# A change to a kernel

A Trainium2 kernel in raw Bass. Each change is traced through the code before it is run; then its result is given, and at the end why.

## The inputs

From the reference program:

~~~python
D_MODEL = 1024
BATCH = 1
SEQ = 512
DEPTH = 2
BLOCK = 128
EPS = 1e-6
HEAD_DIM = 64
SB_HEADS = 8
SW_HEADS = 8
SW_KV_HEADS = 2
SW_GROUP = SW_HEADS // SW_KV_HEADS
WINDOW = 128
SB_WIDTH = SB_HEADS * HEAD_DIM
SW_Q_WIDTH = SW_HEADS * HEAD_DIM
SW_KV_WIDTH = SW_KV_HEADS * HEAD_DIM
EVEN_SPLITS = [SB_WIDTH, SB_WIDTH, SB_WIDTH, SW_Q_WIDTH, SW_KV_WIDTH, SW_KV_WIDTH]
EVEN_IN_WIDTH = sum(EVEN_SPLITS)
EVEN_OUT_WIDTH = SB_WIDTH + SW_Q_WIDTH
REL_BUCKETS = 32
REL_MAX_DIST = 128
MLA_HEADS = 16
MLA_NOPE_DIM = 64
MLA_ROPE_DIM = 32
MLA_V_DIM = 64
MLA_Q_RANK = 384
MLA_KV_RANK = 256
MLA_DOWN_WIDTH = MLA_Q_RANK + MLA_KV_RANK + MLA_ROPE_DIM
ROPE_THETA = 10000.0
FFN_HIDDEN = -(-8 * D_MODEL // (3 * 256)) * 256
N_EVEN = (DEPTH + 1) // 2
N_ODD = DEPTH // 2
F32 = jnp.float32
DEPTH_2 = 1
MIX_DIM = D_MODEL
RWKV_HEADS = 8
RWKV_HEAD_DIM = 64
RWKV_DIM = RWKV_HEADS * RWKV_HEAD_DIM
LORA_W = 64
LORA_A = 64
LORA_G = 128
DIFF_HEADS = 4
DIFF_HEAD_DIM = 64
Q_BLOCK = 128
def setup_inputs(seed=0):
    out = dict(first_inputs(seed))
    for name, value in second_inputs(seed + 1).items():
        if name != "x":
            out[name + "_2"] = value
    return out
def setup_inputs(seed=0):
    import zlib
    import numpy as np
    out = dict(_drawn_inputs(seed))
    spreads = {}
    factors = {'even_sinks': 2.958,
     'mla_q_norm': 8.0,
     'mla_kv_norm': 7.014,
     'k_k_2': 8.0,
     'ln_x_b_2': 5.959,
     'lambda_q1_2': 4.301,
     'lambda_k1_2': 4.157,
     'lambda_q2_2': 5.789,
     'conv_b_2': 3.486}
    for name, (base, spread) in spreads.items():
        noise = np.random.default_rng([zlib.crc32(name.encode()), seed]).standard_normal(out[name].shape)
        drawn = base * np.exp(spread * noise) if base else spread * noise
        out[name] = __import__('jax').numpy.asarray(drawn.astype(out[name].dtype))
    for name, factor in factors.items():
        out[name] = (out[name] * factor).astype(out[name].dtype)
    return out
~~~

## The kernel

This version passes the check below. Parts that the changes do not touch are left out, as marked.

~~~python
from contextlib import ExitStack
import math
import numpy as np
import concourse.bass as bass
from concourse import mybir
F32 = mybir.dt.float32
F32R = mybir.dt.float32r
BF16 = mybir.dt.bfloat16
I32 = mybir.dt.int32
ACT = mybir.ActivationFunctionType
ALU = mybir.AluOpType
AX = mybir.AxisListType
P = 128
SEQ = 512
D = 1024
KT = D // P
ST = SEQ // P
# ... lines 18 to 20 left out
EPS = 1e-6
# ... lines 22 to 24 left out
CH = 64
NCH = SEQ // CH
LAM_INIT = 0.8 - 0.6
BL = 32
UW = 2048
CONST_COLS = {}
# ... lines 31 to 33 left out
    cols = []
# ... lines 35 to 37 left out
        at = sum(c.shape[1] for c in cols)
# ... lines 39 to 82 left out
VECTORS = [("attn_norm", 16), ("ffn_norm", 16), ("final_norm", 8), ("ln_attn_pre_2", 8), ("ln_attn_post_2", 8),
# ... lines 84 to 87 left out
def units_of(stages, d):
# ... lines 89 to 100 left out
    for s in stages:
# ... lines 102 to 119 left out
        if s == "mix2":
# ... lines 121 to 123 left out
            linear("mix_out", d["w_out_2"][0], D)
        if s == "ffn2":
            ffn(s, d["w_up_2"][0][:, 0:HID], d["w_up_2"][0][:, HID:2 * HID], d["w_down_2"][0])
    first = {}
# ... lines 128 to 135 stand in the diff
SPLIT_NORMS = ("even", "ffn0", "mla", "q", "kv", "ffn1", "pre", "fpre")
SQUARES = {"pre": 16}
LIN_TILES = {"even": 8 + 8 + 4 + 1 + 4 + 8, "mla": 6 + 2 * (8 + 4 + 4) + 8, "mix2": 8 + 8 + 14 + 8}
def build(nc, d, out, scratch, stages):
    units, first = units_of(stages, d)
    NU = len(units)
    norm_use, sq_base, split_base, n_sq, n_split = {}, {}, {}, 0, 0
    square_of = []
    for n, (name, tiles) in enumerate(NORMS):
        norm_use[name], sq_base[name], split_base[name] = n, n_sq, n_split
# ... lines 146 to 156 left out
    with ExitStack() as ctx:
        def sb(name, shape, dt=F32):
            return ctx.enter_context(nc.sbuf_tensor(name, shape, dt))
        def sem(name):
            return ctx.enter_context(nc.semaphore(name))
        bank = [ctx.enter_context(nc.psum_tensor(f"bank{i}", [P, 512], F32)) for i in range(8)]
        nconst = d["const_cols"].shape[1]
        con = sb("con", [P, nconst])
        X = sb("X", [P, KT, SEQ])
        with nc.sbuf_tensor("under_split", [P, 2 * KT * SEQ], F32) as under_split:
            pass
        XH = sb("XH", [P, KT, SEQ], F32R)
        XL = sb("XL", [P, KT, SEQ], F32R)
        w_raw = sb("w_raw", [P, 2, UW])
# ... lines 171 to 176 left out
        small = sb("small", [P, 200])
        ARENA = 101 * 256
        with nc.sbuf_tensor("under_arena", [P, ARENA], F32R) as under_arena:
            pass
        arena = sb("arena", [P, ARENA])
        def C(name):
            at, n = CONST_COLS[name]
            return con[:, at:at + n]
        ident = C("ident")
        taken = [0]
# ... lines 187 to 197 left out
        vcol, vat = {}, 0
# ... lines 199 to 203 left out
        w_loaded = [sem("w_loaded0"), sem("w_loaded1")]
        w_hi_ready = sem("w_hi_ready")
        w_lo_ready = sem("w_lo_ready")
# ... lines 207 to 210 left out
        side_loaded = sem("side_loaded")
        turned = sem("turned")
        turned_out = sem("turned_out")
# ... lines 214 to 220 left out
        stored = sem("stored")
# ... lines 222 to 224 left out
        sq_ready = sem("sq_ready")
        sq_used = sem("sq_used")
        sq_mixed = sem("sq_mixed")
        ss_ready = sem("ss_ready")
        ss_first = sem("ss_first")
        rstd_ready = sem("rstd_ready")
# ... lines 231 to 235 left out
        norm_lo = sem("norm_lo")
        xh_free = sem("xh_free")
# ... lines 238 to 244 stand in the diff
        g_ready = sem("g_ready")
        u_ready = sem("u_ready")
# ... lines 247 to 252 left out
        down_ready = sem("down_ready")
# ... lines 254 to 284 left out
        pos_loaded = sem("pos_loaded")
        rope_arg = sem("rope_arg")
# ... lines 287 to 293 stand in the diff
        sub_rstd = sem("sub_rstd")
        krope_ready = sem("krope_ready")
# ... lines 296 to 343 left out
        rw_yc = sem("rw_yc")
# ... lines 345 to 348 left out
        gn_out = sem("gn_out")
        gn_hi = sem("gn_hi")
        gn_lo = sem("gn_lo")
        taken[0] = 0
        NS = region(1024, 2, 512)
        NTMP = region(1024, 2, 512)
        rstd = region(512)
        squares = arena[:, 0:1536].rearrange("p (a b) -> p a b", b=512)
        sq_acc = arena[:, 1536:2048]
        base0 = taken[0]
        taken[0] = base0
        xtok = region(4096, ST, D)
        vrow = region(3 * P, 3, P)
        taken[0] = base0
        Pb = region(3 * 512, 3, 512)
        PTb = region(2 * 512, 2, 512)
        base1 = taken[0]
# ... lines 366 to 379 left out
        key_blocks = (kTa, arena[:, base0:base0 + 2048].rearrange("p (a b) -> p a b", b=SEQ))
        neg = under_arena[:, base0 + 2048:base0 + 2048 + 2 * P].rearrange("p (a b) -> p a b", b=P)
        sp_high = (sb_at, 0)
        sp_low = ((sb_at + 1280, sb_at + 1280 + 512), (sb_at + 2560, 1280))
        taken[0] = base0
        hid = region(HT * SEQ, HT, SEQ)
# ... lines 386 to 394 stand in the diff
        kc = region(8 * SEQ, 8, SEQ)
        vm = region(ST * 512, ST, 512)
        otok_m = region(ST * D, ST, D)
# ... lines 398 to 403 left out
        taken[0] = base1
# ... lines 405 to 416 left out
        lamv = posb
# ... lines 418 to 424 left out
        taken[0] = base0
# ... lines 426 to 436 left out
        taken[0] = base2
# ... lines 438 to 452 left out
        taken[0] = base0
# ... lines 454 to 457 left out
        taken[0] = base0
# ... lines 459 to 469 left out
        wrinv = small[:, 188:196].rearrange("p (k i) -> p k i", i=4)
        lam = small[:, 44:48]
        ssd = small[:, 138:154]
        mu1 = small[:, 56:70]
        ka1 = small[:, 70:74]
        tabx = small[0:33, 48:56]
# ... lines 476 to 481 stand in the diff
        qs = small[:, 180:184]
        nqs = small[:, 184:188]
# ... lines 484 to 490 left out
        def V3(i, c, tap, half):
            at = c0 + 44 * tap + 22 * half + c
            return vec[:, bass.ds(i * 2 + at, 1)]
        def VB(i, c, half):
            at = vcol["conv_b_2"] + 22 * half + c
# ... lines 496 to 501 left out
        for half in range(2):
# ... lines 503 to 543 left out
        def wv(u, n, kt):
            return [w[:, u % 2, 0:kt * n].rearrange("p (t n) -> p t n", n=n) for w in (w_hi, w_lo)]
        down_base = {s: KT * i for i, s in enumerate(ffn_order)}
        def out_tiles(s):
            return lin_base[s] + LIN_TILES[s] - KT
        def tile_at(name, p):
            return ORDER.get(name, range(KT))[p]
        def x_ready(name, p):
# ... lines 552 to 560 stand in the diff
        xh_freed = {"ffn0": 0, "mla": 7, "ffn1": 14}
        def sq_count(name):
            return SQUARES.get(name, tiles_of[name])
        def all_summed(name):
            return summed(sq_base[name] + sq_count(name) - (name == "post"))
        LAST_POST = sq_base["post"] + KT - 1
        def summed(j):
            return j - (j > LAST_POST)
# ... lines 569 to 574 left out
        def tok_units(stage):
            return [u for u in range(NU) if units[u][0] == stage]
        MLA_TURNS = {2: 0, 5: 1, 8: 2, 11: 3, 14: 4, 17: 5, 21: 6}
        def banded_keys(n):
            pair, i = divmod(n, 4)
# ... lines 580 to 587 left out
        def side(h):
            return slice(CH * h, CH * (h + 1))
        def quarter(q):
# ... lines 591 to 596 stand in the diff
        VAR, GATE = (4, 5), (6, 7)
# ... lines 598 to 603 stand in the diff
        SBSET = ((4, 5, 6), (0, 1, 2))
        SBOUT = (7, 3)
# ... lines 606 to 608 left out
        def _(sp):
            sp.dma_start(con[:, 0:2 * P], d["const_cols"][:, 0:2 * P]).then_inc(setup_loaded, 16)
            sp.dma_start(vrow[:, :, :], d["vec_rows"].rearrange("(a p) n -> p a n", p=P)).then_inc(setup_loaded, 16)
# ... lines 612 to 648 left out
            while u < NU:
# ... lines 650 to 659 left out
                elif stage.startswith("ffn"):
# ... lines 661 to 663 left out
                    with sp.Fori(1, 5) as i:
                        for c in range(2):
                            sp.wait_ge(w_lo_ready, i * 2 + (u + c - 1))
                            src = down[bass.ds(i * (4 * P) + c * 2 * P, 2 * P), :]
# ... lines 668 to 670 left out
                else:
                    if u == first["mix_out"]:
                        inverse_blocks()
# ... lines 674 to 684 stand in the diff
            def link(ins):
                links[0] += 1
                ins.then_inc(pool_link, 1)
                pool.wait_ge(pool_link, links[0])
            def sum_squares(name):
                for k in range(tiles_of[name] - (name == "post")):
                    j = sq_base[name] + k
                    pool.wait_ge(sq_ready, j + 1)
                    if k == 0:
                        if norm_use[name]:
                            pool.wait_ge(ss_ready, norm_use[name])
                            pool.wait_ge(sq_used, summed(j))
                        pool.tensor_copy(sq_acc, squares[:, j % 3, :]).then_inc(sq_used, 1)
                    else:
                        pool.wait_ge(sq_used, summed(j))
                        pool.tensor_tensor(sq_acc, sq_acc, squares[:, j % 3, :], ALU.add).then_inc(sq_used, 1)
# ... lines 701 to 705 left out
            for parity in range(2):
                rows = slice(64 - 64 * parity, 128 - 64 * parity)
# ... lines 708 to 713 left out
            for h in range(8):
                src = bass.AP(scratch.tensor, scratch.offset + 384 * h, [[1, P], [1, 256]])
                pool.dma_start(winrev[:, h, :], src).then_inc(bias_back, 16)
            for s in stages:
                if s == "ffn0":
                    pool.wait_ge(sb_olo, 4)
                    pool.dma_start(posb.bitcast(I32), d["positions"].broadcast_to([P, SEQ])).then_inc(pos_loaded, 16)
# ... lines 721 to 730 stand in the diff
                    sum_squares("kv")
                    pool.wait_ge(sq_used, all_summed("kv"))
                    for half in range(2):
                        for h in range(8):
# ... lines 735 to 737 left out
                            pool.tensor_tensor(qc[64:96, h, :], qc[64:96, h, :], rtmp[64:96, h % 2, :],
                                               ALU.add).then_inc(rope_done, 1)
# ... lines 740 to 826 left out
        def _(act):
            links = [0]
            def link(ins):
                links[0] += 1
                ins.then_inc(act_link, 1)
                act.wait_ge(act_link, links[0])
            def exp_and_log():
                act.preload_act_table_set("natural_log_exp_and_others")
            def split(u):
                if u >= NU:
                    return
                act.wait_ge(w_loaded[u % 2], 16 * (u // 2 + 1))
                if u >= 2:
                    act.wait_ge(w_used, u - 1)
                for to, frm in split_pieces(u, w_raw, w_hi):
                    last = act.activation(to, frm, ACT.Copy)
                last.then_inc(w_hi_ready, 1)
            def square(j, src, scale):
                if j >= 3:
                    act.wait_ge(sq_used, summed(j - 2))
# ... lines 847 to 856 stand in the diff
                act.wait_ge(*x_ready(name, p))
                act.activation(XH[:, k, :], X[:, k, :], ACT.Copy, scale=gain_of(name, k)).then_inc(norm_hi, 1)
            def feed(name):
# ... lines 860 to 869 stand in the diff
                groups, g0, h0 = A["list"], A["g0"], A["h0"]
                def evacuate(n):
                    g = g0 + n
                    h, gi, tiles = groups[n]
                    lo, hi = tiles[0][3], tiles[-1][3] + P * tiles[-1][2]
# ... lines 875 to 877 left out
                    act.activation(PTb[:, g % 2, lo:hi], bank[3 + g % 2][:, lo:hi], ACT.Copy).then_inc(at_pt, 1)
                for n, (h, gi, tiles) in enumerate(groups):
# ... lines 880 to 885 left out
                    src = bank[g % 3]
                    for i, k0, nk, c in tiles:
                        last = act.activation(Pb[:, g % 3, c:c + P * nk], src[:, c:c + P * nk], ACT.Exp,
                                              bias=negm[:, hh % 2, i:i + 1],
# ... lines 890 to 997 left out
            def ffn(s):
# ... lines 999 to 1001 left out
                def up_high(i):
                    act.wait_ge(w_loaded[(u0 + 1) % 2], i * 16 + 16 * ((u0 + 1) // 2 + 1))
                    act.wait_ge(w_used, i * 2 + u0)
                    act.activation(w_hi[:, (u0 + 1) % 2, :], w_raw[:, (u0 + 1) % 2, :], ACT.Copy).then_inc(w_hi_ready, 1)
                def body(i):
                    for c in range(2):
# ... lines 1008 to 1012 left out
                        else:
                            act.wait_ge(hid_done, i * 2 + h0)
                            act.activation(cv[:, c, :], raw_u[:, c, :], ACT.Identity, scale=V3(i, c, 2, 0),
                                           bias=VB(i, c, 0)).then_inc(cv_act, 1)
                    act.wait_ge(w_loaded[u0 % 2], i * 16 + 16 * (u0 // 2 + 2))
                    act.wait_ge(w_used, i * 2 + (u0 + 1))
                    act.activation(w_hi[:, u0 % 2, :], w_raw[:, u0 % 2, :], ACT.Copy).then_inc(w_hi_ready, 1)
                    if s == "ffn2":
                        for c in range(2):
                            act.wait_ge(u_out, i * 2 + (h0 + c + 1))
                            act.activation(cv[:, 2 + c, :], raw_u[:, 2 + c, :], ACT.Identity, scale=V3(i, c, 2, 1),
                                           bias=VB(i, c, 1)).then_inc(cv_act, 1)
# ... lines 1025 to 1032 stand in the diff
                    body(i)
                act.wait_ge(hid_done, h0 + 2)
                ffn_hidden_split(s, u0, 0)
                up_high(HT // 2 - 1)
# ... lines 1037 to 1042 left out
                with act.Fori(0, 4) as i:
                    for c in range(2):
                        slot = (u0 + c) % 2
# ... lines 1046 to 1048 left out
                        for e in range(2):
                            act.activation(XH[:, 2 * c + e:2 * c + e + 1, :],
                                           hid[:, bass.ds(i * 4 + (4 + 2 * c + e), 1), :], ACT.Copy).then_inc(hs_hi, 1)
# ... lines 1052 to 1055 left out
                if s == "ffn1":
                    act.wait_ge(lam_prod, 1)
                    act.activation(lam[:, 0:2], lam[:, 0:2], ACT.Exp).then_inc(lam_exp, 1)
                split(u0 + 10)
# ... lines 1060 to 1072 stand in the diff
            def mla():
                L = lin_base["mla"]
                down = tok_units("mla_down")
                feed("mla")
# ... lines 1077 to 1122 left out
            def mix2():
# ... lines 1124 to 1129 left out
                    k = tile_at("pre", p)
# ... lines 1131 to 1205 left out
                def token_major(c):
                    for i, to in enumerate((Vtok[:, c % 2, :, :], AAtok, KKtok)):
                        act.wait_ge(rw_turn, 3 * c + i + 1)
                        if c >= 1:
                            if i == 0 and c >= 2:
                                act.wait_ge(rw_y, c - 1)
                            if i == 1:
                                act.wait_ge(rw_s, c)
                        act.activation(to, pairs(bank[(6, 4, 5)[i]][:, :]), ACT.Copy).then_inc(rw_tok, 1)
# ... lines 1215 to 1250 left out
                def group_rstd(t):
# ... lines 1252 to 1254 left out
                    link(act.activation(XiT[:, t % 2, :], bank[VAR[t % 2]][:, :], ACT.Ln, scale=1.0 / 64,
                                        bias=epsb[:, 3:4]))
# ... lines 1257 to 1260 left out
                act.wait_ge(rw_yc, NCH)
# ... lines 1262 to 1269 left out
                group_high(3)
                for u in tok_units("mix_out"):
# ... lines 1272 to 1277 stand in the diff
            act.wait_ge(turned_out, 1)
            for s in stages:
                {"even": even, "mla": mla, "mix2": mix2}.get(s, lambda: ffn(s))()
        @block.vector
        def _(dve):
            links = [0]
            def link(ins):
                links[0] += 1
                ins.then_inc(dve_link, 1)
                dve.wait_ge(dve_link, links[0])
# ... lines 1288 to 1302 left out
            def attention(name, between=lambda n: None):
                A = ATT[name]
# ... lines 1305 to 1322 left out
                        dve.tensor_scalar(negm[:, hh % 2, i0:i1 + 1], rowmax[:, hh % 2, i0:i1 + 1], -A["scale"], None,
                                          ALU.mult).then_inc(at_m, 1)
# ... lines 1325 to 1545 left out
            def ffn(s):
# ... lines 1547 to 1549 left out
                def up_low(i):
                    dve.wait_ge(w_hi_ready, i * 2 + (u0 + 2))
                    a = (u0 + 1) % 2
                    dve.tensor_tensor(w_lo[:, a, :], w_raw[:, a, :], w_hi[:, a, :].bitcast(F32),
                                      ALU.subtract).then_inc(w_lo_ready, 1)
                def body(i):
# ... lines 1556 to 1572 left out
                    for c in range(2):
                        dve.wait_ge(u_ready, i * 2 + (h0 + c + 1))
                        to = ut if s != "ffn2" else raw_u[:, 2:4, :]
                        dve.tensor_tensor(to[:, c, :], bank[2 + c][:, :], rstd, ALU.mult).then_inc(u_out, 1)
# ... lines 1577 to 1579 left out
                    for c in range(2):
                        dve.wait_ge(silu_done, i * 2 + (h0 + c + 1))
                        if s != "ffn2":
                            dve.wait_ge(u_out, i * 2 + (h0 + c + 1))
                            other = ut[:, c, :]
                        else:
                            dve.wait_ge(cv_done, i * 4 + (3 + c))
# ... lines 1587 to 1593 stand in the diff
                    up_low(i)
                    body(i)
                hidden_split(0)
                up_low(HT // 2 - 1)
# ... lines 1598 to 1602 left out
                with dve.Fori(0, 4) as i:
                    for c in range(2):
                        slot = (u0 + c) % 2
# ... lines 1606 to 1627 left out
                for p in range(KT):
                    n = DOWN_ORDER[s][p]
                    dve.wait_ge(down_ready, down_base[s] + p + 1)
                    dve.tensor_tensor(X[:, n, :], X[:, n, :], bank[p][:, :], ALU.add).then_inc(down_added, 1)
# ... lines 1632 to 1634 left out
            def add_normed():
                dve.wait_ge(rstd_ready, norm_use["post"] + 1)
                dve.wait_ge(first_normed, KT)
                for k in range(KT):
                    dve.scalar_tensor_tensor(Y2[:, k, :], Y2[:, k, :], gain_of("post", k), rstd,
                                             ALU.mult, ALU.mult).then_inc(scaled_out, 1)
                    dve.wait_ge(scaled_out, k + 1)
# ... lines 1642 to 1668 stand in the diff
                                         ALU.mult, ALU.add).then_inc(cv_one, 1)
                dve.wait_ge(cv_one, i * 4 + (t + 1))
# ... lines 1671 to 1677 stand in the diff
                link(dve.tensor_tensor(t[:, 1, :], v[:, 2, :], v[:, 3, :], ALU.mult))
                dve.tensor_reduce(lam[:, 0:2], t, AX.X, ALU.add).then_inc(lam_prod, 1)
            def rope_table():
                rot = C("rotary")
# ... lines 1682 to 1773 left out
            def mix2():
# ... lines 1775 to 1863 left out
                for u in tok_units("mix_out"):
                    split(u + 1)
                    for t in range(2):
                        n = 2 * (u - first["mix_out"]) + t
# ... lines 1868 to 1873 stand in the diff
                    dve.wait_ge(sq_ready, j + 1)
                    dve.wait_ge(sq_used, summed(j))
                    if k == 0:
                        dve.tensor_copy(sq_acc2, squares[:, j % 3, :]).then_inc(sq_used, 1)
                    else:
                        dve.tensor_tensor(sq_acc2, sq_acc2, squares[:, j % 3, :], ALU.add).then_inc(sq_used, 1)
            def shifted(j, acts):
                dve.wait_ge(lin_act, acts)
                to = rwkv_tile(j)
                dve.scalar_tensor_tensor(to[:, 1:SEQ], shift[:, j % 3, 0:SEQ - 1], V("mu_shift_2", j),
                                         to[:, 1:SEQ], ALU.mult, ALU.add).then_inc(shift_in, 1)
# ... lines 1885 to 1997 left out
        def _(pe):
            def mean_squares(name):
                if norm_use[name]:
                    pe.wait_ge(rstd_ready, norm_use[name])
                pe.wait_ge(sq_used, all_summed(name))
                pe.matmul(bank[7][:, :], C("ones"), sq_acc, start=True, stop=True).then_inc(ss_ready, 1)
# ... lines 2004 to 2068 left out
            def tick(u, at=6):
                pe.matmul(bank[at][:, 0:2], identR[:, :], identR[:, 0:2], start=True, stop=True).then_inc(w_used, 1)
            def attention(name, between=lambda n: None):
                A = ATT[name]
# ... lines 2073 to 2301 left out
            def ffn(s):
                name = s if s != "ffn2" else "fpre"
                u0, h0 = first[s + "_up"], hid_base[s]
                def first_pair():
                    pe.wait_ge(w_lo_ready, u0 + 1)
                    hi, lo = wv(u0, 256, KT)
                    for k in range(KT):
                        pe.wait_ge(norm_lo, split_base[name] + k + 1)
                        for c in range(2):
                            for j, (w, x) in enumerate(((hi, XH), (hi, XL), (lo, XH))):
                                m = pe.matmul(bank[4 + c][:, :], w[:, k, P * c:P * (c + 1)], x[:, k, :],
                                              start=(k == 0 and j == 0), stop=(k == KT - 1 and j == 2))
                            if k == KT - 1:
# ... lines 2315 to 2320 stand in the diff
                        b = (4, 2)[part] + c
                        if c == 0:
                            if part == 0:
# ... lines 2324 to 2330 stand in the diff
                            for j, (w, x) in enumerate(((hi, XH), (hi, XL), (lo, XH))):
# ... lines 2332 to 2356 stand in the diff
                def first_down():
                    hi, lo = wv(u0, D, 2)
                    pe.wait_ge(w_lo_ready, u0 + 1)
                    pe.wait_ge(hs_lo, h0 + 2)
                    for c in range(2):
# ... lines 2362 to 2370 stand in the diff
                def ready_at(j):
                    def wait():
                        pe.wait_ge(w_lo_ready, u0 + j + 1)
# ... lines 2374 to 2402 stand in the diff
                    pe.wait_ge(ot_lo, ot_base["mla"] + t)
                for i in range(ST):
                    m = pe.transpose(bank[7][:, P * i:P * (i + 1)], otok_m[:, i, P * t:P * (t + 1)], ident)
                m.then_inc(ot_turned, 1)
            def mla():
                L = lin_base["mla"]
                pe.wait_ge(down_added, down_base["ffn0"] + 4)
# ... lines 2410 to 2468 left out
            def mix2():
# ... lines 2470 to 2519 left out
                rwkv_chunks()
                group_norm(L)
# ... lines 2522 to 2529 stand in the diff
                if t == 2:
                    pe.wait_ge(rw_max, 4)
                if t == 3:
                    pe.wait_ge(rw_vc, 1)
                pe.matmul(bank[CENTRE[t]][:, :], C("half_ones"), vv[:, t, :], start=True, stop=True).then_inc(rw_vm, 1)
            def lora_up():
                pe.wait_ge(rw_lora, 1)
                pe.wait_ge(wup_loaded, 48)
                for n in range(8):
                    t, part = divmod(n, 2)
# ... lines 2540 to 2709 left out
def kernel(**inputs):
# ... lines 2711 to 2714 left out
    rows = [np.asarray(inputs[n]).reshape(-1, P) for n, _ in VECTORS]
# ... lines 2716 to 2725 left out
    scratch = nc.dram_tensor("bias_rows", (8, 384), F32, kind="Internal").ap()
    build(nc, d, out, scratch, STAGES)
    return run(nc, [feeds], core_ids=[0]).results[0]["out"]
~~~

## The check

Each version is built for the chip and then run in the instruction-level simulator with its race detector on. The run must end, and the outputs must be finite and agree with the reference within bounds. A version can fail by a data race, a semaphore race, a deadlock, NaN or inf, wrong values, a read of memory that it has not written, or a refusal by the build. The simulator fills memory that was never written with NaN and refuses most reads of bytes that still belong to an earlier tile.

## Change 1, to the kernel above

~~~diff
--- before.py
+++ after.py
@@ -128,8 +128,7 @@
     for n, (name, _) in enumerate(units):
         first.setdefault(name, n)
     return units, first
-NORMS = [("even", 8), ("ffn0", 8), ("mla", 8), ("q", 3), ("kv", 2), ("ffn1", 8), ("pre", 8), ("post", 8), ("fpre", 8),
-         ("fpost", 8)]
+NORMS = [("even", 8), ("ffn0", 8), ("mla", 8), ("q", 3), ("kv", 2), ("ffn1", 8), ("pre", 8), ("post", 8), ("fpre", 8)]
 AFTER_DOWN = (2, 3, 4, 5, 6, 7, 0, 1)
 ORDER = {"mla": AFTER_DOWN, "pre": AFTER_DOWN}
 DOWN_ORDER = {"ffn0": AFTER_DOWN, "ffn1": AFTER_DOWN, "ffn2": tuple(range(8))}
@@ -238,7 +237,8 @@
         first_normed = sem("first_normed")
         normed_out = sem("normed_out")
         scaled_out = sem("scaled_out")
-        f_kept = sem("f_kept")
+        out_mean = sem("out_mean")
+        out_added = sem("out_added")
         lin_ready = sem("lin_ready")
         lin_act = sem("lin_act")
         lin_free = sem("lin_free")
@@ -287,7 +287,6 @@
         rope_ready = sem("rope_ready")
         rope_done = sem("rope_done")
         alibi_loaded = sem("alibi_loaded")
-        lam_loaded = sem("lam_loaded")
         lam_prod = sem("lam_prod")
         lam_exp = sem("lam_exp")
         sub_sum = sem("sub_sum")
@@ -386,9 +385,13 @@
         sg = region(2 * 512, 2, 512)
         cv = region(4 * 512, 4, 512)
         gp, ut = cv[:, 0:2, :], cv[:, 2:4, :]
+        fin_at = taken[0]
         Y2 = region(KT * SEQ, KT, SEQ)
         raw_u = region(4 * 512, 4, 512)
         early_at = (taken[0], taken[0] + 3 * 512)
+        own_hi, own_lo = (under_arena[:, base1 + UW * i:base1 + UW * (i + 1)] for i in range(2))
+        gain_row = arena[:, fin_at:fin_at + D]
+        fin = arena[:, fin_at + D:fin_at + D + ST * D].rearrange("p (a n) -> p a n", n=D)
         early_hi, early_lo = (under_arena[:, at:at + 1024].rearrange("p (a b) -> p a b", b=512) for at in early_at)
         taken[0] = base1
         qc = region(8 * SEQ, 8, SEQ)
@@ -476,6 +479,10 @@
         epsb = small[:, 154:158]
         subg = small[:, 158:159]
         eps2 = small[:, 159:160]
+        fsq = small[:, 74:82]
+        fmean = small[:, 82:86]
+        frstd = small[:, 86:90]
+        junk = [cv[:, i, :] for i in range(4)] + [sg[:, i, :] for i in range(2)] + [squares[:, i, :] for i in range(2)]
         gain12 = small[:, 160:168]
         gain1c = small[:, 168:176]
         rcol = small[:, 176:180]
@@ -552,9 +559,9 @@
             return {"even": (turned_out, 1 + p + 1), "ffn0": (lin_free, out_tiles("even") + p + 1),
                     "mla": (down_added, down_base["ffn0"] + p + 1), "ffn1": (lin_free, out_tiles("mla") + p + 1),
                     "pre": (down_added, down_base["ffn1"] + p + 1), "post": (lin_free, out_tiles("mix2") + p + 1),
-                    "fpre": (normed_out, p + 1), "fpost": (down_ready, down_base["ffn2"] + p + 1)}[name]
+                    "fpre": (normed_out, p + 1)}[name]
         GAIN = {"even": ("attn_norm", 0), "ffn0": ("ffn_norm", 0), "mla": ("attn_norm", 8), "ffn1": ("ffn_norm", 8),
-                "fpre": ("ln_ffn_pre_2", 0), "post": ("ln_attn_post_2", 0), "fpost": ("ln_ffn_post_2", 0),
+                "fpre": ("ln_ffn_pre_2", 0), "post": ("ln_attn_post_2", 0),
                 "q": ("mla_q_norm", 0), "kv": ("mla_kv_norm", 0)}
         def gain_of(name, k):
             return gain12[:, k:k + 1] if name == "pre" else V(GAIN[name][0], GAIN[name][1] + k)
@@ -591,6 +598,10 @@
             return slice(BL * q, BL * (q + 1))
         def pairs(x):
             return x.rearrange("p (a b) -> p a b", a=4)
+        def feature_blocks(x):
+            return x.rearrange("p (a b) -> p a b", b=P)
+        def token_major(half, t):
+            return X[:, 4 * half:4 * half + 4, P * t:P * (t + 1)]
         def XT(c):
             return XTbd[c // 4][:, 4 * (c % 4):4 * (c % 4) + 4, :]
         inv = nc.dram_tensor("inverse_blocks", (3, P, BL * BL), F32, kind="Internal").ap()
@@ -598,6 +609,7 @@
         CENTRE = (4, 5, 7, 4)
         ABANK = (7, 5, 7, 6)
         PRE = (4, 5, 7, 4, 5, 7, 4, 5)
+        TURN_BANK = (0, 1, 0, 1, 0, 1, 6, 7)
         EVEN_TURNS = ((0, 7), (2, 7), (1, 7), (3, 4))
         SBOFF = {0: 0, 1: 512, 3: 896, 2: 1024}
         SBANK = {0: (0, 0), 1: (1, 0), 3: (1, 384), 2: (2, 0)}
@@ -674,11 +686,13 @@
                         sp.wait_ge(rw_al, NCH)
                     load_plain(u)
                     u += 1
-            for k in range(KT):
-                sp.wait_ge(turned_out, 9 + k + 1)
-                sp.dma_start(out[0].rearrange("(a p) n -> p a n", p=P)[:, :, P * k:P * (k + 1)],
-                             xtok[:, :, P * k:P * (k + 1)]).then_inc(stored, 16)
-            sp.wait_ge(stored, 16 * KT)
+            for t in range(ST):
+                rows = slice(P * t, P * (t + 1))
+                sp.wait_ge(normed_out, KT + t + 1)
+                sp.dma_start(out[0][rows, 512:D], fin[:, t, 512:D]).then_inc(stored, 16)
+                sp.wait_ge(out_added, t + 1)
+                sp.dma_start(out[0][rows, 0:512], fin[:, t, 0:512]).then_inc(stored, 16)
+            sp.wait_ge(stored, 16 * 2 * ST)
         @block.gpsimd
         def _(pool):
             links = [0]
@@ -721,10 +735,17 @@
                 if s in ("ffn0", "ffn1"):
                     sum_squares(s)
                     if s == "ffn1":
-                        pool.dma_start(lamv[:, 0:256], d["lambdas"].broadcast_to([P, 256])).then_inc(lam_loaded, 16)
+                        pool.dma_start(lamv[:, 0:256], d["lambdas"].broadcast_to([P, 256])).then_inc(side_loaded, 16)
                 if s == "ffn2":
                     sum_squares("post")
-                    sum_squares("fpre")
+                    at = vcol["ln_ffn_post_2"]
+                    gains = d["vec_rows"][at:at + KT, :].rearrange("a p -> (a p)").unsqueeze(0)
+                    pool.wait_ge(normed_out, KT)
+                    pool.dma_start(gain_row, gains.broadcast_to([P, D])).then_inc(side_loaded, 16)
+                    for t in range(ST):
+                        o = feature_blocks(fin[:, t, 0:512])
+                        pool.wait_ge(scaled_out, KT + 2 * t + 1)
+                        pool.tensor_tensor(o, o, token_major(0, t), ALU.add).then_inc(out_added, 1)
                 if s == "mla":
                     sum_squares("mla")
                     sum_squares("q")
@@ -847,10 +868,7 @@
                 act.activation(squares[:, j % 3, :], src, ACT.Square, scale=scale).then_inc(sq_ready, 1)
             def mean_square(name, p):
                 act.wait_ge(*x_ready(name, p))
-                src = {"post": Y2[:, p, :], "fpost": bank[p][:, :]}.get(name, X[:, tile_at(name, p), :])
-                if name == "fpost" and p == 0:
-                    act.wait_ge(f_kept, 1)
-                    src = Y2[:, 0, :]
+                src = Y2[:, p, :] if name == "post" else X[:, tile_at(name, p), :]
                 square(sq_base[name] + p, src, 1.0 / 32)
             def high(name, p):
                 k = tile_at(name, p)
@@ -860,10 +878,21 @@
                 for p in range(KT):
                     high(name, p)
                     mean_square(name, p)
+                    if name == "fpre" and p >= 5:
+                        turned_kept(p - 5)
+                if name == "fpre":
+                    turned_kept(3)
+            def turned_kept(k):
+                act.wait_ge(turned, 9 + k + 1)
+                act.activation(X[:, k, :], bank[TURN_BANK[k]][:, :], ACT.Copy).then_inc(turned_out, 1)
+            def own_split(u):
+                act.wait_ge(w_loaded[u % 2], 16 * (u // 2 + 1))
+                act.wait_ge(gn_out, 4)
+                act.wait_ge(rw_yc, NCH)
+                act.activation(own_hi, w_raw[:, u % 2, :], ACT.Copy).then_inc(w_hi_ready, 1)
             def reciprocal_root(name, to=rstd, eps=epsb[:, 0:1]):
                 act.wait_ge(ss_ready, norm_use[name] + 1)
-                src = bank[0 if name == "fpost" else 7]
-                link(act.activation(to, src[:, :], ACT.Ln, bias=eps))
+                link(act.activation(to, bank[7][:, :], ACT.Ln, bias=eps))
                 act.activation(to, to, ACT.Exp, scale=-0.5).then_inc(rstd_ready, 1)
             def attention(name, between=lambda n: None):
                 A = ATT[name]
@@ -1025,8 +1054,12 @@
                         for c in range(2):
                             act.wait_ge(cv_done, i * 4 + (c + 1))
                             act.activation(sg[:, c, :], cv[:, c, :], ACT.Gelu_apprx_tanh).then_inc(silu_done, 1)
-                up_high(0)
+                if s != "ffn2":
+                    up_high(0)
                 reciprocal_root(s if s != "ffn2" else "fpre")
+                if s == "ffn2":
+                    for k in range(4, KT):
+                        turned_kept(k)
                 body(0)
                 with act.Fori(1, HT // 2 - 1) as i:
                     up_high(i)
@@ -1060,13 +1093,15 @@
                 ffn_hidden_split(s, u0, 10)
                 split(u0 + 11)
                 if s == "ffn2":
-                    for k in range(KT):
-                        mean_square("fpost", k)
-                    reciprocal_root("fpost")
-                    for k in range(KT):
-                        act.wait_ge(turned, 9 + k + 1)
-                        act.activation(xtok[:, :, P * k:P * (k + 1)], bank[k][:, :].rearrange("p (a n) -> p a n", n=P),
-                                       ACT.Copy).then_inc(turned_out, 1)
+                    for t in range(ST):
+                        for n in range(2):
+                            i = 2 * t + n
+                            act.wait_ge(down_ready, down_base["ffn2"] + i + 1)
+                            act.activation(junk[i], bank[i][:, :], ACT.Square, scale=1.0 / 32,
+                                           accum_out=fsq[:, i:i + 1]).then_inc(sq_ready, 1)
+                        act.wait_ge(out_mean, t + 1)
+                        link(act.activation(frstd[:, t:t + 1], fmean[:, t:t + 1], ACT.Ln))
+                        act.activation(frstd[:, t:t + 1], frstd[:, t:t + 1], ACT.Exp, scale=-0.5).then_inc(rstd_ready, 1)
             def head_pair_high(t):
                 act.wait_ge(ot_turned, ot_base["mla"] + t + 1)
                 act.activation(XH[:, t, :], bank[7][:, :], ACT.Copy).then_inc(ot_hi, 1)
@@ -1272,6 +1307,8 @@
                     split(u + 1)
                     for t in range(2):
                         mean_square("post", 2 * (u - first["mix_out"]) + t)
+                        if t == 0 and u == tok_units("mix_out")[-1]:
+                            own_split(u + 2)
                 reciprocal_root("post")
             exp_and_log()
             act.wait_ge(setup_ready, 1)
@@ -1587,7 +1624,8 @@
                             other = cv[:, 2 + c, :]
                         dve.tensor_tensor(hid[:, bass.ds(i * 2 + c, 1), :], sg[:, c, :].unsqueeze(1),
                                           other.unsqueeze(1), ALU.mult).then_inc(hid_done, 1)
-                up_low(0)
+                if s != "ffn2":
+                    up_low(0)
                 dve.wait_ge(rstd_ready, norm_use[s if s != "ffn2" else "fpre"] + 1)
                 body(0)
                 with dve.Fori(1, HT // 2 - 1) as i:
@@ -1642,27 +1680,34 @@
                     dve.tensor_tensor(X[:, k, :], X[:, k, :], Y2[:, k, :], ALU.add).then_inc(normed_out, 1)
                     if k >= 1:
                         low("fpre", k - 1)
+                        sum_square(k - 1)
                 low("fpre", KT - 1)
+                sum_square(KT - 1)
+            def sum_square(k):
+                j = sq_base["fpre"] + k
+                if k == 0:
+                    return
+                dve.wait_ge(sq_ready, j + 1)
+                if k == 1:
+                    dve.wait_ge(ss_ready, norm_use["fpre"])
+                    dve.tensor_tensor(sq_acc, squares[:, (j - 1) % 3, :], squares[:, j % 3, :], ALU.add).then_inc(sq_used, 2)
+                else:
+                    dve.wait_ge(sq_used, summed(j))
+                    dve.tensor_tensor(sq_acc, sq_acc, squares[:, j % 3, :], ALU.add).then_inc(sq_used, 1)
             def last_norm():
-                j0, d0 = sq_base["fpost"], down_base["ffn2"]
-                dve.wait_ge(down_ready, d0 + 1)
-                dve.tensor_copy(Y2[:, 0, :], bank[0][:, :]).then_inc(f_kept, 1)
-                for k in range(KT):
-                    dve.wait_ge(sq_ready, j0 + k + 1)
-                    if k == 0:
-                        dve.wait_ge(ss_ready, norm_use["fpost"])
-                        dve.tensor_copy(sq_acc, squares[:, j0 % 3, :]).then_inc(sq_used, 1)
-                    else:
-                        dve.wait_ge(sq_used, summed(j0 + k))
-                        dve.tensor_tensor(sq_acc, sq_acc, squares[:, (j0 + k) % 3, :], ALU.add).then_inc(sq_used, 1)
-                dve.wait_ge(rstd_ready, norm_use["fpost"] + 1)
-                dve.wait_ge(f_kept, 1)
-                for k in range(KT):
-                    f = Y2[:, 0, :] if k == 0 else bank[k][:, :]
-                    dve.scalar_tensor_tensor(Y2[:, k, :], f, gain_of("fpost", k), rstd,
-                                             ALU.mult, ALU.mult).then_inc(scaled_out, 1)
-                    dve.wait_ge(scaled_out, KT + k + 1)
-                    dve.tensor_tensor(X[:, k, :], X[:, k, :], Y2[:, k, :], ALU.add).then_inc(normed_out, 1)
+                dve.wait_ge(side_loaded, 64)
+                for t in range(ST):
+                    dve.wait_ge(sq_ready, n_sq + 2 * t + 2)
+                    dve.scalar_tensor_tensor(fmean[:, t:t + 1], fsq[:, 2 * t:2 * t + 1], EPS, fsq[:, 2 * t + 1:2 * t + 2],
+                                             ALU.add, ALU.add).then_inc(out_mean, 1)
+                    dve.wait_ge(rstd_ready, len(NORMS) + t + 1)
+                    for n in range(2):
+                        cols = slice(512 * n, 512 * (n + 1))
+                        dve.scalar_tensor_tensor(fin[:, t, cols], bank[2 * t + n][:, :], frstd[:, t:t + 1],
+                                                 gain_row[:, cols], ALU.mult, ALU.mult).then_inc(scaled_out, 1)
+                    o = feature_blocks(fin[:, t, 512:D])
+                    dve.wait_ge(scaled_out, KT + 2 * t + 2)
+                    dve.tensor_tensor(o, o, token_major(1, t), ALU.add).then_inc(normed_out, 1)
             def taps(i, c, half, t):
                 dve.wait_ge(cv_act, i * 4 + (t + 1))
                 dve.scalar_tensor_tensor(cv[:, t, 1:SEQ], raw_u[:, t, 0:SEQ - 1], V3(i, c, 1, half), cv[:, t, 1:SEQ],
@@ -1671,7 +1716,7 @@
                 dve.scalar_tensor_tensor(cv[:, t, 2:SEQ], raw_u[:, t, 0:SEQ - 2], V3(i, c, 0, half), cv[:, t, 2:SEQ],
                                          ALU.mult, ALU.add).then_inc(cv_done, 1)
             def lambda_sums():
-                dve.wait_ge(lam_loaded, 16)
+                dve.wait_ge(side_loaded, 48)
                 v = lamv[:, 0:256].rearrange("p (a b) -> p a b", b=64)
                 t = lamv[:, 256:384].rearrange("p (a b) -> p a b", b=64)
                 link(dve.tensor_tensor(t[:, 0, :], v[:, 0, :], v[:, 1, :], ALU.mult))
@@ -1868,6 +1913,11 @@
                         dve.wait_ge(lin_ready, L + 1)
                         dve.tensor_copy(Y2[:, n, :], bank[L % 4][:, :]).then_inc(lin_free, 1)
                         L += 1
+                        if t == 0 and u == tok_units("mix_out")[-1]:
+                            own_split(u + 2)
+            def own_split(u):
+                dve.wait_ge(w_hi_ready, u + 1)
+                dve.tensor_tensor(own_lo, w_raw[:, u % 2, :], own_hi.bitcast(F32), ALU.subtract).then_inc(w_lo_ready, 1)
             def second_squares():
                 for k in range(KT):
                     j = sq_base["pre"] + KT + k
@@ -2315,6 +2365,35 @@
                                 m.then_inc(g_ready, 1)
                     tick(0)
                     mean_squares(name)
+                def turn_kept(k):
+                    if k >= 2 and k < 6:
+                        pe.wait_ge(turned_out, 9 + k - 1)
+                    pe.wait_ge(sq_ready, sq_base["fpre"] + k + 1)
+                    for i in range(ST):
+                        m = pe.transpose(bank[TURN_BANK[k]][:, P * i:P * (i + 1)], X[:, k, P * i:P * (i + 1)], ident)
+                    m.then_inc(turned, 1)
+                def first_four():
+                    pe.wait_ge(w_lo_ready, u0 + 2)
+                    parts = (wv(u0, 256, KT), [w.rearrange("p (t n) -> p t n", n=256) for w in (own_hi, own_lo)])
+                    for k in range(KT):
+                        pe.wait_ge(norm_lo, split_base[name] + k + 1)
+                        if k >= 4:
+                            turn_kept(k - 4)
+                        for part, (hi, lo) in enumerate(parts):
+                            if part == 1 and k == KT - 1:
+                                mean_squares(name)
+                            for c in range(2):
+                                for j, (w, x) in enumerate(((hi, XH), (hi, XL), (lo, XH))):
+                                    m = pe.matmul(bank[(4, 2)[part] + c][:, :], w[:, k, P * c:P * (c + 1)], x[:, k, :],
+                                                  start=(k == 0 and j == 0), stop=(k == KT - 1 and j == 2))
+                                if k == KT - 1:
+                                    m.then_inc((g_ready, u_ready)[part], 1)
+                    tick(0)
+                    tick(0)
+                    for k in range(4, KT):
+                        if k == 7:
+                            pe.wait_ge(rstd_ready, norm_use[name] + 1)
+                        turn_kept(k)
                 def pair(i, part):
                     pe.wait_ge(w_lo_ready, i * 2 + (u0 + part + 1))
                     for c in range(2):
@@ -2324,7 +2403,7 @@
                                 pe.wait_ge(g_out, i * 2 + h0)
                             elif not isinstance(i, int):
                                 pe.wait_ge(u_out, i * 2 + h0)
-                            elif s != "ffn2":
+                            else:
                                 pe.wait_ge(lin_free, out_tiles({"ffn0": "even", "ffn1": "mla"}[s]) + KT)
                         hi, lo = wv(u0 + part, 256, KT)
                         for k in range(KT):
@@ -2332,25 +2411,37 @@
                                 m = pe.matmul(bank[b][:, :], w[:, k, P * c:P * (c + 1)], x[:, k, :],
                                               start=(k == 0 and j == 0), stop=(k == KT - 1 and j == 2))
                         m.then_inc(g_ready if part == 0 else u_ready, 1)
+                    if s == "ffn2":
+                        pe.wait_ge(turned_out, 9 + KT)
                     tick(0)
-                first_pair()
-                pair(0, 1)
+                if s == "ffn2":
+                    first_four()
+                else:
+                    first_pair()
+                    pair(0, 1)
                 with pe.Fori(1, HT // 2) as i:
                     pair(i, 0)
                     pair(i, 1)
                 u0 = first[s + "_down"]
                 pe.wait_ge(g_out, h0 + HT)
-                def down_unit(slot, start, stop, ready):
+                def operands(p, w, c, a, row):
+                    if s == "ffn2":
+                        t, n = divmod(p, 2)
+                        return a[:, row, P * t:P * (t + 1)], w[:, c, 512 * n:512 * (n + 1)]
+                    n = DOWN_ORDER[s][p]
+                    return w[:, c, P * n:P * (n + 1)], a[:, row, :]
+                def down_unit(slot, stop, ready):
                     hi, lo = wv(slot, D, 2)
-                    for c in range(2):
-                        if c == 0:
-                            ready()
-                        for p, n in enumerate(DOWN_ORDER[s]):
-                            for j, (w, a) in enumerate(((hi, XH), (hi, XL), (lo, XH))):
-                                m = pe.matmul(bank[p][:, :], w[:, c, P * n:P * (n + 1)], a[:, (hslot[0] + c) % 4, :],
-                                              start=(start and c == 0 and j == 0), stop=(stop and c == 1 and j == 2))
-                            if stop and c == 1:
-                                m.then_inc(down_ready, 1)
+                    ready()
+                    steps = [(c, p) for c in range(2) for p in range(KT)]
+                    if stop and s == "ffn2":
+                        steps = [(c, p) for p in range(KT) for c in range(2)]
+                    for c, p in steps:
+                        for j, (w, a) in enumerate(((hi, XH), (hi, XL), (lo, XH))):
+                            left, right = operands(p, w, c, a, (hslot[0] + c) % 4)
+                            m = pe.matmul(bank[p][:, :], left, right, start=False, stop=(stop and c == 1 and j == 2))
+                        if stop and c == 1:
+                            m.then_inc(down_ready, 1)
                     if not stop:
                         m.then_inc(w_used, 1)
                     hslot[0] = (hslot[0] + 2) % 4
@@ -2362,9 +2453,9 @@
                         for i, p in enumerate((0, 1, 6, 7, 4, 5, 2, 3)):
                             if c == 0 and i == 6:
                                 pe.wait_ge(u_out, h0 + HT)
-                            n = DOWN_ORDER[s][p]
                             for j, (w, a) in enumerate(((hi, early_hi), (hi, early_lo), (lo, early_hi))):
-                                m = pe.matmul(bank[p][:, :], w[:, c, P * n:P * (n + 1)], a[:, c, :],
+                                left, right = operands(p, w, c, a, c)
+                                m = pe.matmul(bank[p][:, :], left, right,
                                               start=(c == 0 and j == 0), stop=False)
                     m.then_inc(w_used, 1)
                 hslot = [2]
@@ -2374,29 +2465,17 @@
                         pe.wait_ge(hs_lo, h0 + 2 * j + 2)
                     return wait
                 first_down()
-                down_unit(u0 + 1, False, False, ready_at(1))
+                down_unit(u0 + 1, False, ready_at(1))
                 with pe.Fori(0, 4) as i:
                     for c in range(2):
                         def wait(c=c):
                             pe.wait_ge(w_lo_ready, i * 2 + (u0 + 3 + c))
                             pe.wait_ge(hs_lo, i * 4 + (h0 + 4 + 2 * c + 2))
-                        down_unit(u0 + c, False, False, wait)
-                down_unit(u0 + 10, False, True, ready_at(10))
+                        down_unit(u0 + c, False, wait)
+                down_unit(u0 + 10, True, ready_at(10))
                 if s != "ffn2":
                     pe.wait_ge(down_added, down_base[s] + 1)
                     tick(0, 0)
-                    return
-                pe.wait_ge(rstd_ready, norm_use["fpost"])
-                pe.wait_ge(sq_used, all_summed("fpost"))
-                pe.wait_ge(f_kept, 1)
-                pe.matmul(bank[0][:, :], C("ones"), sq_acc, start=True, stop=True).then_inc(ss_ready, 1)
-                for k in range(KT):
-                    if k == 0:
-                        pe.wait_ge(rstd_ready, norm_use["fpost"] + 1)
-                    pe.wait_ge(normed_out, KT + k + 1)
-                    for i in range(ST):
-                        m = pe.transpose(bank[k][:, P * i:P * (i + 1)], X[:, k, P * i:P * (i + 1)], ident)
-                    m.then_inc(turned, 1)
             def turn_pair(t):
                 pe.wait_ge(at_on, ATT["mla1"]["h0"] + max(2 * t - 6, 0))
                 if t >= 1:
@@ -2522,8 +2601,8 @@
                 linear("mix_out", L + 2, skip=1)
                 pe.wait_ge(rstd_ready, norm_use["post"])
                 pe.wait_ge(sq_used, all_summed("post"))
+                pe.matmul(bank[7][:, :], C("ones"), sq_acc, start=True, stop=False)
                 pe.wait_ge(sq_ready, LAST_POST + 1)
-                pe.matmul(bank[7][:, :], C("ones"), sq_acc, start=True, stop=False)
                 pe.matmul(bank[7][:, :], C("ones"), squares[:, LAST_POST % 3, :], start=False, stop=True)\
                     .then_inc(ss_ready, 1)
             def value_mean(t):
~~~

### Trace

1. The hunks, in order.
- NORMS drops "fpost", so nine norms remain; n_sq follows.
- Semaphores: f_kept and lam_loaded go, out_mean and out_added come.
- Arena views are added: own_hi and own_lo at base1, gain_row and fin at fin_at. New columns of small are fsq, fmean and frstd; junk is a list of eight scratch tiles.
- Helpers: feature_blocks, token_major, TURN_BANK; x_ready and GAIN lose fpost.
- SP stores fin by token block, in two halves.
- Pool: the lambda DMA moves to side_loaded; the fpre sums go; a gain_row DMA and four adds come.
- ACT: turned_kept, own_split, a per-token final root.
- DVE: sum_square for fpre, a new last_norm, own_split.
- PE: turn_kept, first_four, swapped operands in the down projection, the final mean and turns removed, a wait moved in the post mean.

2. Arena offsets. NS, NTMP and rstd take 2560 columns, so base0=2560 and base1=5120. hid is 22*512=11264, ending at 13824; sg ends at 14848, cv at 16896=fin_at. Y2 is 16896..20992, raw_u 20992..23040, early tiles from 23040. gain_row is 16896..17920 and fin 17920..22016. fin therefore covers Y2 and raw_u tiles 0 and 1, inside ARENA=25856.

3. Can gain_row or fin hit live Y2 or raw_u? The DMA has `pool.wait_ge(normed_out, KT)`; the eighth normed_out follows every DVE read of Y2. ACT's Y2 squares precede the post root. fin[3] is written by DVE after the last tap, and ACT's raw_u reads were awaited through cv_act. Both overlaps are ordered.

4. own_hi is 5120..7168 and own_lo 7168..9216, inside hid tiles 5 to 12. Body(2) is the first writer of tile 5, and it needs u_ready beyond first_four's two, so PE has finished reading. Before that, mix2 data may lie there. ACT reaches own_split only after mean_square("post", 6), whose lin_free comes from DVE's seventh mix_out copy, itself behind PE's seventh linear tile; gn_out 4 and rw_yc are waited too. The mix2 regions themselves are left out, but those waits cover the engines that the printed lines show.

5. own_split counts. Let u0 be the first ffn2_up unit; the last mix_out unit is u0-1, so u+2 is u0+1. ACT splits u0, then u0+1, making w_hi_ready u0+2. DVE waits `u + 1` = u0+2 and raises w_lo_ready to u0+2. first_four waits exactly that. The skipped up_high(0) and up_low(0) are the same two increments. Does the load of u0+1 wait for something later? The printed load pattern waits for the low split of unit minus 2, that is u0-1, already done by DVE. No cycle appears.

6. fpre squares, with base=LAST_POST+1. Pool ends with sq_used=base-1. DVE: k=0 nothing; k=1 adds 2, giving base+1; k=2 waits summed(base+2)=base+1; k=7 ends at base+7, equal to all_summed("fpre"). ACT p=3 reuses the slot of k=0 and waits summed(base+1)=base, met only after both were read. ACT p=2 reuses LAST_POST's slot, which PE read before the post rstd on which normed_out rests. sq_acc is overwritten after ss_ready 8, when PE has read the post sum.

7. Could feed and first_four block each other? ACT p=5 does high, mean_square, then turned_kept(0), waiting turned 10. PE at k=4 needs norm_lo for tile 4, done by DVE in iteration 5 after X[5]; DVE's sum_square(3) precedes it and needs only ACT p=3. At p=6 PE k=5 needs low(5), in iteration 6. At p=7 PE k=6 needs turned_out 10, that is turned_kept(0). turned_kept(3) needs PE k=7, turned_out 11 and low(7); sum_square(6) before it needs mean_square(6), already past. mean_squares at k=7 needs sum_square(7), whose square preceded turned_kept(2). All advance.

8. X is overwritten in place. turned_kept(0) writes X[0] after PE's transpose, which followed norm_lo 5 and sq_ready; DVE's low(0) and ACT's own reads are over. For k=4..7 norm_lo 8 has been waited. The transpose puts tokens on partitions, so `X[:, 4*half:4*half+4, P*t:...]` is 128 by 4 by 128 and holds features 512*half onward.

9. Banks. Turns use 0,1,0,1,0,1,6,7. For k=4 the wait is turned_out 12, meaning bank 0's k=2 copy is over. Bank 6 receives two ticks and then turn 6; later ticks follow `pe.wait_ge(turned_out, 9 + KT)`. Bank 7 holds the mean until rstd_ready norm_use+1, then turn 7. Banks 2 to 5 hold the four sums, so no ACT read meets a PE write. first_down reaches bank 0 after turned_out 17. The Trainium skill says PSUM must be guarded by bank and quadrant; the waits do that.

10. ACT after feed: the root needs ss_ready from first_four; turned_kept(4..7) need turns 4..7. Turn 5 waits turned_out 13, given by turned_kept(3) before the root. Turn 7 waits for the root. This closes.

11. Down projection. For p=2t+n, left is hidden by 128 tokens and right is hidden by 512 outputs, so the bank holds tokens by 512 features. first_down alone starts each bank, so start=False everywhere later is correct. The last unit runs p outside c and signals eight down_ready. Both operands are F32R as before.

12. Final norm. ACT squares bank 2t+n with scale 1/32 and accumulates 512 values into fsq; two halves sum to the mean over 1024. sq_ready reaches n_sq+2t+2, DVE adds EPS and raises out_mean; ACT takes Ln, linked, then Exp, making rstd_ready 9+t+1. Junk tiles cv, sg and squares: hid_done and sq_used readers finished before down_ready. Is columns 74:90 of small free? Its other names are left out; nothing printed uses them in ffn2.

13. scaled_out is 8 after add_normed; t=0 gives 9 and 10, matching Pool's KT+2t+1 and DVE's KT+2t+2. Pool touches columns 0:512 only, SBUF only; DVE the rest. SP waits normed_out 9+t and out_added t+1. stored ends at 128.

14. side_loaded at 48 and 64 implies two earlier DMAs; those lines are left out. gain_row reads rows at vcol, feature order k*128+p, matching the columns. The inner token_major(c) of ACT's mix2 is local to it and does not reach Pool or DVE.

15. Post mean: the first matmul into bank 7 now precedes the LAST_POST wait, yet sq_used for seven squares puts ACT and DVE past group norm. Closed.

16. Forecast: no fault is certain. The riskiest new access is the in-place overwrite of X by turned_kept, closed by `pe.wait_ge(norm_lo, split_base[name] + k + 1)` ahead of the turns. Residual doubt lies in left-out side_loaded counts and mix2 layout. A pass is expected.

Verdict before the run: it passes the check (chance of passing: 83 in 100).

### Result

The version passed the check. It also gave the right result on a Trainium2 chip.

## Why change 1 passed

A near version deadlocked:

~~~text
DeadlockException: Deadlock detected!
simulate(): machine quiescent with 36 timeline(s) still parked — deadlock:
  core 0 I-1532: parked on SemWait { wait: SyncWait { sync_type: semaphore, id: 116, ant_name: Some("turned"), wait_mode: sem_ge_imm, wait_value: Some(10), wait_reg: None }, receive_overhead_ns: 8 }
  core 0 I-154: parked on SemWait { wait: SyncWait { sync_type: semaphore, id: 103, ant_name: Some("w_lo_ready"), wait_mode: sem_ge_imm, wait_value: Some(48), wait_reg: None }, receive_overhead_ns: 0 }
[cut]
~~~

From that version to this one:

~~~diff
--- before.py
+++ after.py
@@ -879,7 +879,8 @@
                     high(name, p)
                     mean_square(name, p)
-                    if p >= 5:
+                    if name == "fpre" and p >= 5:
                         turned_kept(p - 5)
-                turned_kept(3)
+                if name == "fpre":
+                    turned_kept(3)
             def turned_kept(k):
                 act.wait_ge(turned, 9 + k + 1)
~~~

`feed(name)` is a shared ACT routine: `feed("mla")` calls it too. The change places the in-place turn of X inside it, and each `turned_kept(k)` begins with `act.wait_ge(turned, 9 + k + 1)`. The PE increments that can meet 10 and above come from `turn_kept`, called only in `first_four`, which runs only when `s == "ffn2"`. The guards `if name == "fpre" and p >= 5:` and `if name == "fpre":` therefore keep the wait in the one feed that has a producer.

The near version had `if p >= 5:` and an unguarded `turned_kept(3)`. Its message shows `turned` parked at `wait_value: Some(10)`, which is `turned_kept(0)`, reached at p = 5. An earlier feed then stops ACT before ffn2 is reached, so PE never raises `turned` to 10. Which feed that was is not named; the first one to run is likely. The `w_lo_ready` wait for 48 is likely a consequence.

Within "fpre" the two queues do alternate: turn 2 waits for `turned_out` 10, given by `turned_kept(0)`, and turn 3 for 11, given by `turned_kept(1)`. The deciding rule comes from the code and the message: a shared routine may wait, in each call, only for counts that a producer can reach without that wait.

The trace in hindsight. The forecast was right. Step 7 decided most of it: its turn and square counts for "fpre" recount correctly. It did not test the other callers of `feed`, where the near version hung; the guards were never quoted. Steps 4, 5, 12, 14 and 15 rested partly on left-out lines: the mix2 layout, the plain loads, the other names in `small`, the earlier `side_loaded` DMAs and the group norm's use of bank 7. The passing run settles these for this build in the simulator, and the right chip result agrees.

To carry over. When a change puts a semaphore wait into a routine shared by several stages, list every caller and check that, for each one that reaches the wait, a producer is able to reach that count without it.
